# A change to a kernel

A Trainium2 kernel in Tile. Each change is traced through the code before it is run; then its result is given, and at the end why.

## The inputs

From the reference program:

~~~python
D_MODEL = 1024
BATCH = 1
SEQ = 1024
DEPTH = 1
CTX_LEN = 256
GRID_W = 64
EPS = 1e-6
ATT_HEADS = 8
ATT_KV_HEADS = 2
ATT_GROUP = ATT_HEADS // ATT_KV_HEADS
ATT_HEAD_DIM = 64
WINDOW = 128
ATT_BLOCK = 128
ROPE_BASE = 10000.0
ROPE_AXIS_DIM = ATT_HEAD_DIM // 2
ML_HEADS = 4
ML_V_DIM = 128
ML_QK_DIM = 64
ML_CHUNK = 64
ML_CONV = 3
ATT_WIDTH = ATT_HEADS * ATT_HEAD_DIM
ATT_KV_WIDTH = ATT_KV_HEADS * ATT_HEAD_DIM
ML_WIDTH = ML_HEADS * ML_V_DIM
ML_QK_WIDTH = ML_HEADS * ML_QK_DIM
ML_GATES = 4 * ML_HEADS
MIX_WIDTH = ATT_WIDTH + ML_WIDTH
FFN_HIDDEN = -(-8 * D_MODEL // (3 * 256)) * 256
COLS = (ATT_WIDTH, ATT_KV_WIDTH, ATT_KV_WIDTH, ML_QK_WIDTH, ML_QK_WIDTH, ML_WIDTH, ML_WIDTH, ML_GATES)
IN_WIDTH = sum(COLS)
SPLIT_AT = tuple(sum(COLS[:i + 1]) for i in range(len(COLS) - 1))
kernel_name = 'hymba_style_mlstm_swa_sandwich_adaln_block'
_drawn_inputs = setup_inputs
def setup_inputs(seed: int = 0) -> dict:
    key = jax.random.key(seed)
    ks = jax.random.split(key, 20)
    nrm = lambda k, shape, s: jax.random.normal(k, shape, jnp.float32) * s
    fgt = jnp.linspace(3.0, 6.0, ML_HEADS, dtype=jnp.float32)
    zh = jnp.zeros((ML_HEADS,), jnp.float32)
    gate_base = jnp.concatenate([zh, fgt, zh, fgt])
    return {
        'x': nrm(ks[0], (BATCH, SEQ, D_MODEL), 1.0),
        'c': nrm(ks[1], (BATCH, D_MODEL), 1.0),
        'ctx': nrm(ks[2], (BATCH, CTX_LEN, D_MODEL), 1.0),
        'c_ctx': nrm(ks[3], (D_MODEL,), 1.0),
        'w_ada': nrm(ks[4], (DEPTH, D_MODEL, 6 * D_MODEL), 0.5 * D_MODEL ** -0.5),
        'b_ada': nrm(ks[5], (DEPTH, 6 * D_MODEL), 0.02),
        'g_pre_mix': 1.0 + nrm(ks[6], (DEPTH, D_MODEL), 0.05),
        'w_in': nrm(ks[7], (DEPTH, D_MODEL, IN_WIDTH), D_MODEL ** -0.5),
        'w_conv_qk': nrm(ks[8], (DEPTH, ML_CONV, 2 * ML_QK_WIDTH), ML_CONV ** -0.5),
        'b_gates': gate_base[None, :] + nrm(ks[9], (DEPTH, ML_GATES), 0.1),
        'attn_sink': nrm(ks[10], (DEPTH, ATT_HEADS), 0.5),
        'g_mlstm_out': 1.0 + nrm(ks[11], (DEPTH, ML_WIDTH), 0.05),
        'w_out': nrm(ks[12], (DEPTH, MIX_WIDTH, D_MODEL), MIX_WIDTH ** -0.5),
        'g_post_mix': 1.0 + nrm(ks[13], (DEPTH, D_MODEL), 0.05),
        'g_pre_ffn': 1.0 + nrm(ks[14], (DEPTH, D_MODEL), 0.05),
        'w_ffn_in': nrm(ks[15], (DEPTH, D_MODEL, 2 * FFN_HIDDEN), D_MODEL ** -0.5),
        'w_ffn_out': nrm(ks[16], (DEPTH, FFN_HIDDEN, D_MODEL), FFN_HIDDEN ** -0.5),
        'g_post_ffn': 1.0 + nrm(ks[17], (DEPTH, D_MODEL), 0.05),
    }
def setup_inputs(seed=0):
    import zlib
    import numpy as np
    out = dict(_drawn_inputs(seed))
    spreads = {}
    factors = {'g_pre_mix': 2.849,
     'attn_sink': 64.0,
     'g_mlstm_out': 4.108,
     'g_post_mix': 3.656,
     'g_pre_ffn': 2.853,
     'g_post_ffn': 3.802}
    for name, (base, spread) in spreads.items():
        noise = np.random.default_rng([zlib.crc32(name.encode()), seed]).standard_normal(out[name].shape)
        drawn = base * np.exp(spread * noise) if base else spread * noise
        out[name] = __import__('jax').numpy.asarray(drawn.astype(out[name].dtype))
    for name, factor in factors.items():
        out[name] = (out[name] * factor).astype(out[name].dtype)
    return out
~~~

## The kernel

This version passes the check below. Parts that the changes do not touch are left out, as marked.

~~~python
from contextlib import ExitStack
import numpy as np
import concourse.bacc as bacc
import concourse.bass as bass
import concourse.tile as tile
from concourse import mybir
from concourse.bass_utils import run_bass_kernel_spmd
F32 = mybir.dt.float32
F32R = mybir.dt.float32r
AF = mybir.ActivationFunctionType
ALU = mybir.AluOpType
PSUM = bass.MemoryType.PSUM
ADD, SUB, MUL, MAX, MIN = ALU.add, ALU.subtract, ALU.mult, ALU.max, ALU.min
P = 128
D = 1024
KT = D // P
S = 1024
NT = S // P
L = 256
NC_ = L // P
H = 2816
HT = H // P
# ... lines 23 to 26 left out
CID, CUP, CLO, CSEL, CIND = 0, 128, 256, 384, 512
# ... lines 28 to 33 left out
def body(tc, x, ctx, vecs, bcv, bada, gqm, gqf, wada, ws1, ws2, wt, wout, wfi, wfo,
# ... lines 35 to 37 left out
    dma = nc.sync.dma_start
    def open_pool(name, bufs=1, side="left", space=None):
        kw = dict(name=name, bufs=bufs, reuse_waits="tile")
        if space is not None:
            kw["space"] = space
        else:
            kw["side"] = side
        p = tc.tile_pool(**kw)
        return p, p.__enter__()
    def close(p):
        p[0].__exit__(None, None, None)
    def split(hi, lo, raw):
        act.copy(hi, raw)
        dve.tensor_tensor(lo, raw, hi.bitcast(F32), SUB)
# ... lines 52 to 55 left out
    def mm3(ps, a, b, first, last, more=False):
        kw = dict(skip_group_check=more)
        pe.matmul(ps, a[0], b[0], start=first, stop=False, **kw)
        pe.matmul(ps, a[0], b[1], start=False, stop=False, **kw)
        pe.matmul(ps, a[1], b[0], start=False, stop=last, **kw)
    def bcast(ap_row, n=P):
        return ap_row.broadcast_to([n, ap_row.shape[-1]])
    def hcast(t, n=4, w=P):
        return t.rearrange("p (h o) -> p h o", o=1).broadcast_to([t.shape[0], n, w])
# ... lines 65 to 71 left out
    ones = c.tile([P, P], F32, name="ones")
    mF = c.tile([P, P], F32, name="mF")
    mB = c.tile([P, P], F32, name="mB")
    csil = c.tile([P, KT, 2], F32, name="csil")
    st = c.tile([P, 64], F32, name="st")
    scol = c.tile([P, 2, KT], F32, name="scol")
    hcol = c.tile([P, 2, KT], F32, name="hcol")
    sfc = c.tile([P, KT], F32, name="sfc")
    hfc = c.tile([P, KT], F32, name="hfc")
# ... lines 81 to 84 left out
    ident = cst[:, CID:CID + P]
# ... lines 86 to 91 left out
    gtm_d = tc.dram_tile([1, D], F32, name="gtm_d")
    rp = open_pool("R")
    def R(k, name, shape, dt=F32):
        t = rp[1].tile([P, RW], dt, name=name, tag=f"r{k}")
        n = int(np.prod(shape))
        v = t[:, 0:n]
        if len(shape) == 2:
            v = v.rearrange("p (a b) -> p a b", b=shape[1])
        elif len(shape) == 3:
            v = v.rearrange("p (a b c) -> p a b c", b=shape[1], c=shape[2])
        elif len(shape) == 4:
            v = v.rearrange("p (a b c d) -> p a b c d", b=shape[1], c=shape[2], d=shape[3])
        return v
# ... lines 105 to 116 left out
    hl = [htp[1].tile([P, 4, S], F32R, name=f"hl{i}") for i in range(2)]
# ... lines 118 to 124 left out
    a_d = tc.dram_tile([P, P], F32, name="a_d")
# ... lines 126 to 138 left out
    def rms_r(dst, ss):
        act.activation(dst, ss, AF.Sqrt, bias=epst, scale=1.0 / D)
        dve.reciprocal(dst, dst)
    def prep_a(i):
        j = i - NT
        xt = xts[i] = R(4 + i % 4, f"xt{i}", (D,))
# ... lines 145 to 150 left out
        xt = xts.pop(i)
        q, j = (0, i) if i < NT else (1, i - NT)
        hs, ls = (hh, hl) if i < NT else (ch, cl)
        tok = slice(j * P, (j + 1) * P)
        rw = hraw.pop(i)
        for b in range(2):
            pt = pa.tile([P, 4, P], F32, name="pt", tag="tp", bufs=2)
# ... lines 158 to 169 left out
        for kt in range(KT):
# ... lines 171 to 173 left out
                wh, wl = (w2_tile(p, kt // 2 % 2, f"wa{p}{sec}_{kt}")[:, 0:D] for p in "hl")
# ... lines 175 to 194 left out
        for kt in range(KT):
# ... lines 196 to 214 left out
        sl = slice((i - NT) * P, (i - NT + 1) * P)
        return ch[b][:, k, sl], cl[b][:, k, sl]
    def slab(i, n, wh, wl):
        ps = pa.tile([P, 512], F32, name="slab", tag="mm", bufs=4)
        for kt in range(KT):
# ... lines 220 to 225 left out
        ps = slab(i, 272, w1h, w1l)
# ... lines 227 to 253 left out
    def gates():
# ... lines 255 to 264 left out
        act.activation(tm, tm, AF.Ln, bias=one)
# ... lines 266 to 278 left out
        src = v[0]
        dve.tensor_copy(src[64:128, 0:128], u[64:128])
        for k in range(7):
            sh = 1 << k
            dst = cm[64:128] if k == 6 else v[(k + 1) % 2][64:128, 0:128]
            dve.tensor_tensor(dst, src[64:128, 0:128], src[64:128, sh:128 + sh], MAX)
            src = v[(k + 1) % 2]
# ... lines 286 to 302 left out
        act.activation(dc, c1, AF.Exp, bias=mc)
# ... lines 304 to 306 left out
        act.activation(win, aa, AF.Exp, bias=mc)
# ... lines 308 to 310 left out
        pt = pa.tile([P, 3, P], F32, name="pgt", tag="gx", bufs=2)
# ... lines 312 to 320 left out
    def rows_of(n, d):
        s_ = n + 2 if d == 0 else 9 - n
# ... lines 323 to 325 left out
    def ml_weights(n):
        wt_ = R(6 + n % 3, f"w{n}", (2, 4, P))
        for d in range(2):
            s_, r0 = rows_of(n, d)
# ... lines 330 to 337 left out
        ps = slab(i, 384, w2h, w2l)
# ... lines 339 to 368 left out
        ps = [pa.tile([P, 512], F32, name=f"t{j}_{i}", tag="mm", bufs=4) for i in range(3 if with_ctx else 2)]
        for kt in range(KT):
# ... lines 371 to 382 left out
    def conv(ps, w, dsts, scale):
        for seg, d in enumerate(dsts):
            n = L if seg else S
            rw = q2.tile([P, S + 2], F32, name="cr", tag="cr")
# ... lines 387 to 401 left out
    def rope(ps, dst, scale):
        a = q2.tile([P, S + 2], F32, name="ra", tag="cr")
        b = R(15, "rb", (S,))
        for i in range(2):
            sl = slice(i * 512, (i + 1) * 512)
# ... lines 407 to 411 left out
    acc = {}
# ... lines 413 to 422 left out
    def ada_rest2(sec):
        a = acc[sec]
        if sec == 2:
            gr = T(1, "gr")[0:1]
            dma(gr, gqm)
            for i in range(2):
                sl = slice(i * 512, (i + 1) * 512)
# ... lines 430 to 434 left out
        ps = pa.tile([P, KT], F32, name=f"ar{sec}", tag="gx", bufs=2)
        for kt in range(KT):
# ... lines 437 to 455 left out
    def state_step(d, s_):
# ... lines 457 to 461 left out
        kp = kps[d]
# ... lines 463 to 477 left out
    qds, qhl, prs, wo = {}, {}, {}, {}
# ... lines 479 to 490 left out
    def ml_queries(d, j):
        t = qpp[1].tile([P, NT, P], F32, name=f"qb{d}{j}", tag="qb", bufs=2)
        for hb in range(2):
            r = d * 64 + 8 + 2 * j + hb
            src = w_d[r:r + 29:4, :].rearrange("(o m) t -> o m t", o=1).broadcast_to([64, NT, P])
# ... lines 496 to 503 left out
    for j, name in enumerate(TILES):
# ... lines 505 to 508 left out
        ps = tproj(j, name in ("mk0", "mk1", "ak"))
# ... lines 510 to 514 left out
        elif name == "ak":
            kr, ks = R(6, "kr", (S,)), R(7, "ks", (S,))
# ... lines 517 to 519 left out
            th = T(0, "kth")
            for a, b, w, dst in ((kr, ks, S, slice(0, S)), (kc[:, 0:L], kc[:, L:2 * L], L, slice(S, S + L))):
# ... lines 522 to 524 left out
                for g in range(2):
                    act.copy(k2[g][0:64, dst], (b if g else a)[0:64])
                    lo = (a if g else b)[64:P]
# ... lines 528 to 542 left out
        if name == "aq3":
            close(p2)
            aqp = open_pool("attq")
# ... lines 546 to 551 left out
            pool.tensor_scalar(nsk, nsk, -1.0, 1.0, MUL, MUL)
# ... lines 553 to 555 left out
            qpp = open_pool("qb")
# ... lines 557 to 559 left out
        if 0 <= j - 3 < 9:
            s_ = j - 3
            if s_ >= 1 and s_ % 2 == 1:
                k = (s_ - 1) // 2
                cst_[k] = R(k, f"cs{k}", (2, 2, 2, 129))
            for d in range(2):
                state_step(d, s_)
    close(qpp)
    close(htp)
    close(psA)
# ... lines 570 to 576 stand in the diff
        return pb.tile([P, 4, P], F32, name="pt", tag="pt", bufs=3)
    wts, qps, hss = {}, {}, {}
    def ml_load(n):
        wts[n] = R((10, 12, 14)[n % 3], f"wl{n}", (2, 4, P))
        dma(wts[n].rearrange("p d h t -> p (d h t)"), w_dr[n])
        qps[n] = R((13, 15)[n % 2], f"qp{n}", (2, 2, P))
        for d in range(2):
            m = 7 - n if d else n
            dma(qps[n][:, d], q_dr[d, :, :, m * P:(m + 1) * P].rearrange("j p t -> p j t"))
        t = R((9, 11)[n % 2], f"hs{n}", (2, 4, P))
        dma(t[:, 1], so_d[:, :, n * P:(n + 1) * P].rearrange("h p t -> p h t"))
        hss[n] = t[:, 0], t[:, 1]
    def ml_scores(n):
        cols = slice(n * P, (n + 1) * P)
        wt_ = wts[n]
        pS = pb.tile([P, 1024], F32, name="s", tag="s", bufs=2)
        for j in range(2):
            for hb in range(2):
                r = slice(hb * 64, hb * 64 + 64)
                pe.matmul(pS[:, hb * 512 + j * P:hb * 512 + (j + 1) * P], mk[j][r, cols], mq[j][r, cols],
                          start=True, stop=True)
        for d in range(2):
            for hb in range(2):
                w = wt_[:, d, hb::2]
                dve.tensor_tensor(w, w, pS[:, hb * 512:hb * 512 + 2 * P].rearrange("p (j t) -> p j t", j=2), MUL)
    def ml_values(n, d, hb):
        wt_, qp_, hs = wts[n], qps[n], hss[n][0]
        s_, r0 = rows_of(n, d)
# ... lines 605 to 613 left out
        dve.scalar_tensor_tensor(dn, den, -1.0, dn, MUL, MAX)
        dve.reciprocal(dn, dn)
        for j in range(2):
            t = hs[:, 2 * j + hb]
            if d == 0:
                act.activation(t, pv[:, j, 0:128], AF.Copy, scale=dn[:, j:j + 1])
            else:
                dve.scalar_tensor_tensor(t, pv[:, j, 0:128], dn[:, j:j + 1], t, MUL, ADD)
    def ml_norm(n):
        hs = hss[n][0]
        sq = qa.tile([P, 4], F32, name="sq", tag="sq", bufs=2)
        for h in range(4):
            junk = qa.tile([P, P], mybir.dt.bfloat16, name="junk", tag="junk")
            act.activation(junk, hs[:, h], AF.Square, accum_out=sq[:, h:h + 1])
        act.activation(sq, sq, AF.Ln, bias=epst, scale=1.0 / 128)
        act.activation(sq, sq, AF.Exp, scale=-0.5)
        pool.tensor_tensor(hs, hs, hcast(sq), MUL)
    def ml_out(n):
        hs, so = hss.pop(n)
        pt = bank()
        for h in range(4):
            pe.transpose(pt[:, h, :], hs[:, h, :], ident)
# ... lines 636 to 642 stand in the diff
        wo[j] = h, l
    def blocks(n):
        kb0, kb1 = max(n - 1, 0), min(n + 1, NT - 1)
        return kb0, kb1, kb1 - kb0 + 1
    class Soft:
        def __init__(self, i):
            self.i = i
            self.n, self.g = items[i]
            self.pr = prs[i] = qa.tile([P, 4, PW], F32, name="pr_", tag="pr", bufs=3)
            sm = qa.tile([P, 2, 4], F32, name="sm", tag="sm", bufs=3)
            self.mn, self.l = sm[:, 0], sm[:, 1]
            pool.tensor_copy(self.pr[:, :, 0:1], nsk[:, 4 * self.g:4 * self.g + 4].rearrange("p (h o) -> p h o", o=1))
        def scores(self, h):
            n, g = self.n, self.g
            kb0, kb1, nb = blocks(n)
            w = nb * P + L
            m0 = 1 if n == 0 else 5 if n == NT - 1 else 0
            s0 = 512 - nb * P
            qh, ql = qhl[self.i]
            ps = pb.tile([P, 1024], F32, name="s", tag="s", bufs=2)
            for o, kc in ((ps[:, s0:512], slice(kb0 * P, (kb1 + 1) * P)), (ps[:, 512:512 + L], slice(S, S + L))):
                pe.matmul(o, qh[:, h, :], k2[g][:, kc], start=True, stop=False)
                pe.matmul(o, ql[:, h, :], k2[g][:, kc], start=False, stop=True)
            dve.tensor_tensor_reduce(out=self.pr[:, h, 1:w + 1], in0=ps[:, s0:s0 + w],
                                     in1=mask[:, m0:m0 + w // P].rearrange("p a b -> p (a b)"), scale=-1.0,
# ... lines 668 to 679 left out
    class Values:
# ... lines 681 to 687 left out
        def tr(self, t):
            pt = bank()
            for h in range(4):
                pe.transpose(pt[:, h, :], self.pr[:, h, 1 + t * P:1 + (t + 1) * P], ident)
            th = qa.tile([P, 4, P], F32R, name="th_", tag="pth", bufs=3)
# ... lines 693 to 695 left out
        def mm(self, t):
            vt = self.kb0 + t if t < self.nb else NT + t - self.nb
            v2 = av2[:, vt, 2 * self.g:2 * self.g + 2].rearrange("p a v -> p (a v)")
            th, tl = self.p.pop(t)
# ... lines 700 to 718 left out
    for i in range(NIT):
# ... lines 720 to 723 left out
        for k in (PLAN_ML if i < NT else PLAN).split():
# ... lines 725 to 733 left out
            elif op == "O":
                b.out()
            elif op == "A" and a:
                a.scores(n)
            elif op == "N" and a:
                a.norm(n)
            elif op == "V" and i < NT:
                ml_values(i, n // 2, n % 2)
            elif op == "x" and i < NT:
                ml_norm(i)
            elif op == "s" and i + 1 < NT:
                ml_scores(i + 1)
            elif op == "z" and 1 <= i <= NT:
                ml_out(i - 1)
            elif op == "l" and i > NT:
                wout_load(NIT - i)
    close(atp)
    close(aqp)
    close(akp)
    close(gp)
    close(vp)
    close(psB)
    psC = open_pool("psC", space=PSUM)
# ... lines 757 to 909 stand in the diff
        elif k == 2:
            s = tm_[p, "s"]
# ... lines 912 to 1096 stand in the diff
    c = np.zeros((P, NCONST), f)
    c[:, CID:CID + P] = np.eye(P, dtype=f)
    c[:, CUP:CUP + P] = np.triu(np.ones((P, P), f))
    c[:, CLO:CLO + P] = np.tril(np.ones((P, P), f))
    r = np.arange(P)
    head, slot, dr = r % 4, (r // 4) % 16, r // 64
    p = np.arange(P)
    c[:, CSEL:CSEL + P] = (head[:, None] % 2 == p[None, :] // 64)
    col = np.arange(64)
    cd, cs, cj = col // 32, (col // 2) % 16, col % 2
    c[:, CIND:CIND + 64] = ((dr[:, None] == cd) & (slot[:, None] == cs) & (head[:, None] // 2 == cj))
    tok = np.arange(S)
    inv = np.power(f(10000.0), -np.arange(16, dtype=f) / f(16)).astype(f)
    row, colp = (tok // 64).astype(f), (tok % 64).astype(f)
    cos, sin = np.zeros((P, S), f), np.zeros((P, S), f)
# ... lines 1112 to 1117 left out
def pack(i):
# ... lines 1119 to 1141 left out
    wo = a["w_out"][0]
    wop = np.stack([np.concatenate([wo[64 * j:64 * j + 64], wo[256 + 64 * j:256 + 64 * j + 64]], 0) for j in range(4)]
# ... lines 1144 to 1165 left out
~~~

## The check

Each version is built for the chip and then run in the instruction-level simulator with its race detector on. The run must end, and the outputs must be finite and agree with the reference within bounds. A version can fail by a data race, a semaphore race, a deadlock, NaN or inf, wrong values, a read of memory that it has not written, or a refusal by the build. The simulator fills memory that was never written with NaN and refuses most reads of bytes that still belong to an earlier tile. Tile gives a tile its slot at its first write; tiles of one tag take their slots in the order in which the code first writes them, while other ready work may be reordered; a deadlock over slots is found when the kernel is built. The race detector takes semaphore waits and drains, with what follows from them, as order. Queue order serves between TensorE's matmuls and transposes, except in the row-tile case below; on another engine it does not order a compute instruction's write after an earlier compute instruction's read, whatever the distance. It also counts as data races, when nothing orders them, two engines on one PSUM bank and 32-partition quadrant, reads included; two matmuls from different row tiles of one tiling mode into one bank and quadrant; and two Pool instructions in which different Q7 cores both read or both write the same 16 partitions, the cores being counted from each operand's start partition. A wait on an engine's compute instruction covers its earlier compute instructions. Most reads of SBUF or PSUM bytes last written under another tensor's name are refused, padding included.

## Change 1, to the kernel above

~~~diff
--- before.py
+++ after.py
@@ -570,7 +570,8 @@
     psB = open_pool("psB", space=PSUM)
     pb = psB[1]
     mixp = open_pool("mix", side="right")
-    mix = [mixp[1].tile([P, 8, P], F32, name=f"mix{n}") for n in range(NT)]
+    mixt = mixp[1].tile([P, NT, 8, P], F32, name="mix")
+    mix = [mixt[:, n] for n in range(NT)]
     atp = open_pool("att")
     qa = atp[1]
     def bank():
@@ -636,7 +637,7 @@
         dve.tensor_tensor(mix[n][:, 4:8, :], pt, so, MUL)
     def wout_load(j):
         h, l = R(2 * j, f"woh{j}", (D,), F32R), R(2 * j + 1, f"wol{j}", (D,), F32R)
-        raw = R(2 * j - 1, f"wor{j}", (D,)) if j else qc.tile([P, D], F32, name="wor0", tag="xt2", bufs=3)
+        raw = R(2 * j - 1, f"wor{j}", (D,)) if j else prp[1].tile([P, 2, D], F32, name="wor0", tag="wr", bufs=2)[:, 0]
         dma(raw, wout[j])
         act.copy(h, raw)
         (pool if j else dve).tensor_tensor(l, raw, h.bitcast(F32), SUB)
@@ -757,153 +758,213 @@
     pc = psC[1]
     prp = open_pool("pre")
     h2p = open_pool("h2")
-    bh = {x: [h2p[1].tile([P, 4, 512], F32R, name=f"b{x}{p}") for p in "hl"] for x in ("11", "21", "22")}
+    bh = {x: [h2p[1].tile([P, 4, 512], F32R, name=f"b{x}{p}", tag=f"b{x}{p}") for p in "hl"] for x in ("11", "21", "22")}
     pC = open_pool("pC")
     qc = pC[1]
-    GTm = qc.tile([P, D], F32, name="GTm")
     x1_d = tc.dram_tile([S, D], F32, name="x1_d")
     a_d = tc.dram_tile([HT, P, S], F32, name="a_d2")
+    s_d = tc.dram_tile([HT, P, S], F32, name="s_d")
+    NJ = HT // 2
+    tb_d = tc.dram_tile([NJ, P, 4, 512], F32, name="tb_d")
+    hid = [i // 2 + NJ * (i % 2) for i in range(HT)]
     wout_load(0)
-    dma(GTm, bcast(gtm_d))
-    def sub(out, a, b, eng=None):
-        (eng or dve).tensor_tensor(out, a, b, SUB)
-    def add(out, a, b, eng=None):
-        (eng or dve).tensor_tensor(out, a, b, ADD)
-    wops = {}
+    order = tc.manual_schedule()
+    order.__enter__()
+    def sub(out, a, b):
+        dve.tensor_tensor(out, a, b, SUB)
+    def add(out, a, b):
+        dve.tensor_tensor(out, a, b, ADD)
+    wops, raws, xts2, mhl, ops_, hx = {}, {}, {}, {}, {}, {}
+    def wload(p):
+        raws[p] = prp[1].tile([P, 2, KT, P], F32, name=f"wr{p}", tag="wr", bufs=2)
+        for h in range(2):
+            dma(raws[p][:, h], wfi[hid[p], h])
     def wgate(p, raw):
         w = prp[1].tile([P, 2, KT, P], F32R, name=f"wg{p}", tag="wg", bufs=3)
         split(w[:, 0], w[:, 1], raw)
         wops[p] = {"11": w[:, :, 0:4], "12": w[:, :, 4:8]}
-    def outproj(n):
-        ps = pc.tile([P, D], F32, name="op", tag="op", bufs=2)
-        xt = qc.tile([P, D], F32, name="xt2", tag="xt2", bufs=3)
-        dma(xt, x[n * P:(n + 1) * P])
-        for hf in (1, 0):
-            mh = qc.tile([P, 4, P], F32R, name="mh", tag="mh", bufs=2)
-            ml = qc.tile([P, 4, P], F32R, name="ml", tag="mlo", bufs=2)
-            split(mh, ml, mix[n][:, 4 * hf:4 * hf + 4, :])
-            for k in range(4):
-                j = 4 * hf + k
-                for i in range(2):
-                    sl = slice(i * 512, (i + 1) * 512)
-                    mm3(ps[:, sl], (mh[:, k], ml[:, k]), (wo[j][0][:, sl], wo[j][1][:, sl]), j == 4, j == 3)
-        return ps, xt
-    def outpost(n, ps, xt):
-        ss, r1, s2, r2 = (st[:, 20 + 4 * n + i:21 + 4 * n + i] for i in range(4))
-        t = qc.tile([P, D], F32, name="t2", tag="tmp", bufs=3)
-        act.activation(t, ps, AF.Square, accum_out=ss)
+    def wq4(p):
+        r = raws[p]
+        return r[:, 0, 0:4], r[:, 0, 4:8], r[:, 1, 0:4], r[:, 1, 4:8]
+    def wsum(p, x):
+        a11, a12, a21, a22 = wq4(p)
+        if x == "S3":
+            sub(a11, a11, a21)
+        elif x == "S1":
+            add(a21, a21, a22)
+        elif x == "S2":
+            sub(a22, a22, a11)
+        else:
+            sub(a12, a12, a22)
+    def xload(n):
+        t = xts2[n] = qc.tile([P, D], F32, name="xt2", tag="xt2", bufs=3)
+        dma(t, x[n * P:(n + 1) * P])
+    def mixsplit(n, hf):
+        h = qc.tile([P, 4, P], F32R, name="mh", tag="mh", bufs=2)
+        l = qc.tile([P, 4, P], F32R, name="ml", tag="mlo", bufs=2)
+        split(h, l, mix[n][:, 4 * hf:4 * hf + 4, :])
+        mhl[n, hf] = h, l
+    def omm(n, hf, ks):
+        if hf and 0 in ks:
+            ops_[n] = pc.tile([P, D], F32, name="op", tag="op", bufs=2)
+        h, l = mhl[n, hf]
+        for k in ks:
+            j = 4 * hf + k
+            for i in range(2):
+                sl = slice(i * 512, (i + 1) * 512)
+                mm3(ops_[n][:, sl], (h[:, k], l[:, k]), (wo[j][0][:, sl], wo[j][1][:, sl]), j == 4, j == 3)
+    def ocol(n):
+        return [st[:, 20 + 4 * n + i:21 + 4 * n + i] for i in range(4)]
+    def opost1(n):
+        ss, r1, _, _ = ocol(n)
+        t = hx[n] = qc.tile([P, D], F32, name="t2", tag="tmp", bufs=2)
+        act.activation(t, ops_[n], AF.Square, accum_out=ss)
         rms_r(r1, ss)
-        dve.scalar_tensor_tensor(t, ps, r1, GTm, MUL, MUL)
-        dve.tensor_tensor(xt, xt, t, ADD)
-        dma(x1_d[n * P:(n + 1) * P], xt)
-        act.activation(t, xt, AF.Square, accum_out=s2)
+        dve.scalar_tensor_tensor(t, ops_[n], r1, GTm, MUL, MUL)
+        add(xts2[n], xts2[n], t)
+    def opost2(n):
+        _, _, s2, r2 = ocol(n)
+        act.activation(hx[n], xts2[n], AF.Square, accum_out=s2)
         rms_r(r2, s2)
-        act.activation(t, xt, AF.Copy, scale=r2)
-        return t
-    rb, rt = {}, {}
-    def outtr(n, t):
-        half, i = n // 4, n % 4
-        tok = slice(i * P, (i + 1) * P)
-        r = mixp[1].tile([P, 2, 4, P], F32, name=f"rq{n}", tag=f"mix{n}")
-        (rt if half else rb)[i] = r
-        raws = []
+        act.activation(hx[n], xts2[n], AF.Copy, scale=r2)
+    def xstore(n):
+        dma(x1_d[n * P:(n + 1) * P], xts2[n])
+    def otr(n):
         for b in range(2):
-            pt = pc.tile([P, 4, P], F32, name="ptc", tag="tp", bufs=2)
+            pt = hx[n, b] = pc.tile([P, 4, P], F32, name="ptc", tag="tp", bufs=2)
             for k in range(4):
                 kk = 4 * b + k
-                pe.transpose(pt[:, k, :], t[:, kk * P:(kk + 1) * P], ident)
-            sl = slice(4 * b, 4 * b + 4)
-            rw = qc.tile([P, 4, P], F32, name="h2w", tag="h2w", bufs=2) if half else r[:, b]
-            dve.tensor_tensor(rw, pt, hcast(sfc[:, sl]), MUL)
-            dve.tensor_tensor(rw, rw, hcast(hfc[:, sl]), ADD)
-            if (half, b) != (1, 0):
-                o = bh[f"{b + 1}{half + 1}"]
-                split(o[0][:, :, tok], o[1][:, :, tok], rw)
-            raws.append(rw)
-        if half:
-            e = dve if i == 3 else pool
-            q11, q21 = rb[i][:, 0], rb[i][:, 1]
-            q12, q22 = raws
-            t1, t3 = r[:, 0], r[:, 1]
-            sub(t3, q22, q12, e)
-            sub(t1, q12, q11, e)
-            add(q11, t3, q11, e)
-            sub(q21, q21, q11, e)
+                pe.transpose(pt[:, k, :], hx[n][:, kk * P:(kk + 1) * P], ident)
+    def omod(n):
+        for kk in range(KT):
+            act.activation(mix[n][:, kk], hx[n, kk // 4][:, kk % 4], AF.Identity, scale=sfc[:, kk:kk + 1],
+                           bias=hfc[:, kk:kk + 1])
+    def bsplit(n, b):
+        half, i = n // 4, n % 4
+        o = bh[f"{b + 1}{half + 1}"]
+        tok = slice(i * P, (i + 1) * P)
+        split(o[0][:, :, tok], o[1][:, :, tok], mix[n][:, 4 * b:4 * b + 4])
+    def tsums(i):
+        q11, q21, q12, q22 = (mix[n][:, 4 * b:4 * b + 4] for n in (i, 4 + i) for b in range(2))
+        sub(q22, q22, q12)
+        sub(q12, q12, q11)
+        add(q11, q22, q11)
+        sub(q21, q21, q11)
+    def h2parts(n, step):
+        if n < 4:
+            bsplit(n, step)
+        elif step == 0:
+            bsplit(n, 1)
+        else:
+            tsums(n - 4)
     def mm_fi(ps, w, b, first):
         for k in range(4):
             mm3(ps, (w[:, 0, k], w[:, 1, k]), b[k], first and k == 0, k == 3, more=not first)
     def bop(x):
         return [(bh[x][0][:, k], bh[x][1][:, k]) for k in range(4)]
     xv, zb, tm_ = {}, {}, {}
-    def banks(p):
+    def fi1(p):
         if p == 2:
             xv[p] = [pc.tile([P, 512], F32, name=f"x2_{i}", tag="fp", bufs=2) for i in range(2)]
         else:
             t = pc.tile([P, D], F32, name=f"xv{p}", tag="op", bufs=2)
             xv[p] = [t[:, 0:512], t[:, 512:D]]
-    def fi1(p):
-        banks(p)
         mm_fi(xv[p][0], wops[p]["11"], bop("11"), True)
     def fi2(p):
         mm_fi(xv[p][1], wops[p]["12"], bop("21"), True)
-    ts = {}
+    th = {}
+    TSRC = {"T2": (8, 0, 0), "T1": (12, 4, 0), "T3": (0, 4, 4), "T4": (4, 0, 4)}
+    def tsplit(x, kp, i0, i1):
+        slot, n0, k0 = TSRC[x]
+        if (x, kp) not in th:
+            th[x, kp] = [R(slot + 2 * kp + p, f"t{x}{p}{kp}", (2, 512), F32R) for p in range(2)]
+        src = mixt[:, n0 + i0:n0 + i1, k0 + 2 * kp:k0 + 2 * kp + 2, :].rearrange("p i k t -> p k i t")
+        hi, lo = (o[:, :, i0 * P:i1 * P].rearrange("p k (i t) -> p k i t", t=P) for o in th[x, kp])
+        act.copy(hi, src)
+        dve.tensor_tensor(lo, src, hi.bitcast(F32), SUB)
+    def top(x):
+        return [(th[x, k // 2][0][:, k % 2], th[x, k // 2][1][:, k % 2]) for k in range(4)]
+    xload(0)
+    mixsplit(0, 1)
+    GTm = qc.tile([P, D], F32, name="GTm")
+    dma(GTm, bcast(gtm_d))
+    xload(1)
+    wload(0)
     for n in range(NT):
-        o = outproj(n)
-        if n >= 2:
-            outtr(n - 2, ts.pop(n - 2))
-        ts[n] = outpost(n, *o)
-        if n in (3, 4, 5):
-            raw = qc.tile([P, KT, P], F32, name="prr", tag="xt2", bufs=3)
-            dma(raw, wfi[n - 3, 0])
-            wgate(n - 3, raw)
-    outtr(NT - 2, ts.pop(NT - 2))
-    for p in range(3):
-        fi1(p)
-        fi2(p)
-        if p == 0:
-            outtr(NT - 1, ts.pop(NT - 1))
+        omm(n, 1, range(4))
+        if n:
+            opost1(n - 1)
+        mixsplit(n, 0)
+        if n > 1:
+            h2parts(n - 2, 0)
+        if n:
+            opost2(n - 1)
+            xstore(n - 1)
+        if n == 1:
+            wload(1)
+        if n + 2 < NT:
+            xload(n + 2)
+        if n > 1:
+            h2parts(n - 2, 1)
+        omm(n, 0, range(2))
+        if n + 1 < NT:
+            mixsplit(n + 1, 1)
+        if n:
+            otr(n - 1)
+            omod(n - 1)
+        omm(n, 0, range(2, 4))
+        if n in (3, 4):
+            wgate(n - 3, raws[n - 3][:, 0])
+        if n == 4:
+            g2 = qc.tile([P, KT, P], F32, name="g2", tag="xt2", bufs=3)
+            dma(g2, wfi[hid[2], 0])
+        if n == 5:
+            wgate(2, g2)
+            for x_ in ("S3", "S1"):
+                wsum(0, x_)
+        if n == 7:
+            for x_ in ("T2", "T1"):
+                for kp in range(2):
+                    tsplit(x_, kp, 0, 2)
+    N1 = NT - 1
+    fi1(0)
+    opost1(N1)
+    h2parts(N1 - 1, 0)
+    opost2(N1)
+    h2parts(N1 - 1, 1)
+    fi2(0)
+    xstore(N1)
+    fi1(1)
+    otr(N1)
     close(pC)
-    th = {}
-    def tsplit(x, slot, src):
-        th[x] = [[R(slot + 2 * kp + p, f"t{x}{p}{kp}", (2, 512), F32R) for p in range(2)] for kp in range(2)]
-        for i in range(4):
-            for kp in range(2):
-                split(*(th[x][kp][p][:, :, i * P:(i + 1) * P] for p in range(2)), src(i)[:, 2 * kp:2 * kp + 2])
-    for x, slot, src in (("T2", 8, lambda i: rb[i][:, 0]), ("T1", 12, lambda i: rt[i][:, 0]),
-                         ("T3", 0, lambda i: rt[i][:, 1]), ("T4", 4, lambda i: rb[i][:, 1])):
-        tsplit(x, slot, src)
-    def top(x):
-        return [(th[x][k // 2][0][:, k % 2], th[x][k // 2][1][:, k % 2]) for k in range(4)]
-    close(mixp)
-    gtp = open_pool("gt", side="right")
-    gacc = gtp[1].tile([P, D], F32, name="gacc")
     wq = open_pool("wq")
     qw = wq[1]
-    def wprep(p):
-        raw = qw.tile([P, 2, KT, P], F32, name=f"wr{p}", tag="wr", bufs=2)
-        for h in range(2):
-            dma(raw[:, h], wfi[p, h])
-        if p >= 3:
-            wgate(p, raw[:, 0])
-        a11, a12, a21, a22 = raw[:, 0, 0:4], raw[:, 0, 4:8], raw[:, 1, 0:4], raw[:, 1, 4:8]
-        sm = qw.tile([P, 4, 4, P], F32, name=f"sm{p}", tag="sm")
-        s3, s2, s1, s4 = (sm[:, i] for i in range(4))
-        sub(s3, a11, a21, pool)
-        sub(s2, a22, s3, pool)
-        add(s1, a21, a22, pool)
-        sub(s4, a12, s2, pool)
-        for x, src, nb in (("S2", s2, 2), ("S1", s1, 2), ("S3", s3, 1), ("22", a22, 1), ("S4", s4, 1)):
-            w = qw.tile([P, 2, 4, P], F32R, name=f"w{x}_{p}", tag=f"w{x}", bufs=nb)
-            split(w[:, 0], w[:, 1], src)
-            wops[p][x] = w
+    def wop(p, x):
+        w = qw.tile([P, 2, 4, P], F32R, name=f"w{x}_{p}", tag=f"w{x}", bufs=2 if x == "22" else 1)
+        split(w[:, 0], w[:, 1], wq4(p)[{"S3": 0, "S4": 1, "S1": 2, "S2": 3, "22": 3}[x]])
+        wops[p][x] = w
     def tmp(p, x):
-        t = qw.tile([P, 512], F32, name=f"e{x}{p}", tag=f"e{x}", bufs=2)
-        tm_[p, x] = t
-        return t
-    def fi_step(p, k):
+        tm_[p, x] = qw.tile([P, 512], F32, name=f"e{x}{p}", tag=f"e{x}", bufs=2 if x == "s" else 1)
+        return tm_[p, x]
+    def fm(p, k):
         w = wops[p]
-        if k in (1, 2) and p >= 3:
-            (fi1 if k == 1 else fi2)(p)
+        if k == 1:
+            return fi1(p)
+        if k == 2:
+            return fi2(p)
+        X = xv[p][0]
+        if k == 6:
+            mm_fi(X, w["S2"], top("T2"), False)
+        elif k == 5:
+            zb[p] = pc.tile([P, 4, P], F32, name=f"z{p}", tag="tp", bufs=2).rearrange("p a b -> p (a b)")
+            mm_fi(zb[p], w["S1"], top("T1"), True)
+        elif k == 7:
+            mm_fi(X, w["S3"], top("T3"), False)
+        elif k == 4:
+            mm_fi(X, w["22"], top("T4"), False)
+        else:
+            mm_fi(zb[p], w["S4"], bop("22"), False)
+    def fpost(p, k):
         X, V_ = xv[p]
         if k == 1:
             act.copy(tmp(p, "s"), X)
@@ -912,185 +973,386 @@
             add(s, s, V_)
             act.activation(s, s, AF.Silu)
         elif k == 6:
-            mm_fi(X, w["S2"], top("T2"), False)
             act.copy(tmp(p, "u"), X)
-        elif k == 5:
-            zb[p] = pc.tile([P, 4, P], F32, name=f"z{p}", tag="tp", bufs=2).rearrange("p a b -> p (a b)")
-            mm_fi(zb[p], w["S1"], top("T1"), True)
         elif k == 7:
-            mm_fi(X, w["S3"], top("T3"), False)
             v = tmp(p, "v")
             act.copy(v, X)
             add(v, v, zb[p])
         elif k == 4:
-            mm_fi(X, w["22"], top("T4"), False)
-            tm_[p, "a"] = qw.tile([P, S], F32, name=f"a{p}", tag="a", bufs=2)
+            tm_[p, "a"] = qw.tile([P, S], F32, name=f"a{p}", tag="a", bufs=3)
             dve.tensor_tensor(tm_[p, "a"][:, 0:512], tm_[p, "s"], X, MUL)
         elif k == 3:
-            mm_fi(zb[p], w["S4"], bop("22"), False)
-            u, a = tm_[p, "u"], tm_[p, "a"]
+            u = tm_[p, "u"]
             add(u, u, zb[p])
             act.activation(u, u, AF.Silu)
-            dve.tensor_tensor(a[:, 512:S], u, tm_[p, "v"], MUL)
-            dma(a_d[p], a)
-    def gtf_part(kt):
-        if kt == 0:
-            pool.memset(gacc, 0.0)
-            dma(gacc[0:1], bada[:, 5 * D:6 * D])
-        if kt < KT:
-            t = gtp[1].tile([P, D], F32, name=f"wf{kt}", tag="wf")
-            dma(t, wada[kt * P:(kt + 1) * P, 5 * D:6 * D])
-            dve.scalar_tensor_tensor(gacc, t, csil[:, kt, 0:1], gacc, MUL, ADD)
-        if kt == KT:
-            g = gtp[1].tile([P, D], F32, name="gqf", tag="wf")
-            dma(g, bcast(gqf))
-            for i in range(2):
-                sl = slice(i * 512, (i + 1) * 512)
-                ps = pc.tile([P, 512], F32, name=f"gtf{i}", tag="fp", bufs=2)
-                pe.matmul(ps, ones, gacc[:, sl], start=True, stop=True)
-                dve.tensor_tensor(gacc[:, sl], ps, g[:, sl], MUL)
-    seq = [(p, k) for p in range(3) for k in (1, 2)]
-    seq += [(0, 6), (0, 5), (0, 7), (1, 6), (0, 4), (0, 3), (1, 5), (1, 7), (2, 6), (1, 4), (1, 3), (2, 5), (2, 7),
-            (3, 1), (2, 4), (2, 3)]
-    for p in range(3, HT):
-        seq += [(p, 2), (p, 6), (p, 5), (p, 7)] + ([(p + 1, 1)] if p + 1 < HT else []) + [(p, 4), (p, 3)]
-    wprep(0)
-    for p, k in seq:
-        if k == 6 and p + 1 < HT:
-            wprep(p + 1)
-        fi_step(p, k)
-        if k == 3 and 4 <= p <= 4 + KT:
-            gtf_part(p - 4)
-    GTf = gacc
+    def fpost3(p):
+        dve.tensor_tensor(tm_[p, "a"][:, 512:S], tm_[p, "u"], tm_[p, "v"], MUL)
+    def astore(p):
+        if p % 2:
+            dma(a_d[hid[p]], tm_[p, "a"])
+        else:
+            dma(a_d[hid[p], :, 0:512], tm_[p, "a"][:, 0:512])
+    def aq4(j):
+        a1, a2 = tm_[2 * j, "a"], tm_[2 * j + 1, "a"]
+        return a1[:, 0:512], a1[:, 512:S], a2[:, 0:512], a2[:, 512:S]
+    def ssums_a(j):
+        a11, a21, a12, a22 = aq4(j)
+        sub(a11, a11, a21)
+        add(a21, a21, a22)
+    def ssums_b(j):
+        a11, a21, a12, a22 = aq4(j)
+        sub(a22, a22, a11)
+        sub(a12, a12, a22)
+    def sstore(j):
+        for i in range(2):
+            dma(s_d[hid[2 * j + i]], tm_[2 * j + i, "a"])
+    bt = {}
+    def bload(j):
+        t = bt[j] = qw.tile([P, 4, 512], F32, name=f"bt{j}", tag="bt")
+        dma(t[:, 2], wfo[j, :, 0:512])
+        dma(t[:, 1], wfo[j, :, 512:D])
+        dma(t[:, 3], wfo[j + NJ, :, 0:512])
+        dma(t[:, 0], wfo[j + NJ, :, 512:D])
+    def bsums(j, step):
+        b22, b12, b11, b21 = (bt[j][:, i] for i in range(4))
+        if step == 0:
+            sub(b22, b22, b12)
+            sub(b12, b12, b11)
+        elif step == 1:
+            add(b11, b22, b11)
+        else:
+            sub(b21, b21, b11)
+    gt = {}
+    def gload(k):
+        if k == 0:
+            gt["acc"] = gtp[1].tile([P, D], F32, name="gacc")
+            pool.memset(gt["acc"], 0.0)
+            dma(gt["acc"][0:1], bada[:, 5 * D:6 * D])
+        t = gt[k] = gtp[1].tile([P, D], F32, name=f"wf{k}", tag="wf")
+        dma(t, wada[k * P:(k + 1) * P, 5 * D:6 * D] if k < KT else bcast(gqf))
+    def gacc(k):
+        if k < KT:
+            dve.scalar_tensor_tensor(gt["acc"], gt[k], csil[:, k, 0:1], gt["acc"], MUL, ADD)
+            return
+        for i in range(2):
+            sl = slice(i * 512, (i + 1) * 512)
+            ps = pc.tile([P, 512], F32, name=f"gtf{i}", tag="fp", bufs=2)
+            pe.matmul(ps, ones, gt["acc"][:, sl], start=True, stop=True)
+            gt["p", i] = ps
+    def gmul():
+        for i in range(2):
+            sl = slice(i * 512, (i + 1) * 512)
+            dve.tensor_tensor(gt["acc"][:, sl], gt["p", i], gt[KT][:, sl], MUL)
+    def tsp(x, i0, i1):
+        for kp in range(2):
+            tsplit(x, kp, i0, i1)
+    def wsums(p, xs="S3 S1 S2 S4"):
+        for x in xs.split():
+            wsum(p, x)
+    fpost(0, 1)
+    wop(0, "22")
+    wsums(0, "S2 S4")
+    tsp("T2", 2, 3)
+    omod(N1)
+    fi2(1)
+    wop(0, "S2")
+    h2parts(N1, 0)
+    h2parts(N1, 1)
+    fi1(2)
+    tsp("T2", 3, 4)
+    tsp("T1", 2, 4)
+    wop(0, "S1")
+    fpost(1, 1)
+    fm(0, 6)
+    tsp("T3", 0, 4)
+    wop(0, "S3")
+    fm(0, 5)
+    fpost(0, 6)
+    fpost(0, 2)
+    fm(0, 7)
+    tsp("T4", 0, 4)
+    close(mixp)
+    gtp = open_pool("gt", side="right")
+    wop(1, "22")
+    fm(2, 2)
+    fpost(0, 7)
+    wop(0, "S4")
+    wload(2)
+    wsums(1)
+    fm(0, 4)
+    wop(1, "S2")
+    wop(1, "S1")
+    fm(0, 3)
+    fpost(0, 4)
+    wop(1, "S3")
+    fm(1, 6)
+    fpost(0, 3)
+    wop(1, "S4")
+    fpost3(0)
+    wload(3)
+    fpost(2, 1)
+    fm(1, 5)
+    fpost(1, 6)
+    fpost(1, 2)
+    astore(0)
+    fm(1, 7)
+    wop(2, "22")
+    wgate(3, raws[3][:, 0])
+    fm(3, 1)
+    fpost(1, 7)
+    wsums(2)
+    fm(1, 4)
+    wop(2, "S2")
+    fm(1, 3)
+    fpost(1, 4)
+    wop(2, "S1")
+    fm(2, 6)
+    fpost(1, 3)
+    wop(2, "S3")
+    fpost3(1)
+    wop(2, "S4")
+    wload(4)
+    fpost(3, 1)
+    fm(2, 5)
+    fpost(2, 6)
+    fpost(2, 2)
+    astore(1)
+    fm(2, 7)
+    wop(3, "22")
+    fm(3, 2)
+    fpost(2, 7)
+    wsums(3)
+    fm(2, 4)
+    ssums_a(0)
+    ssums_b(0)
+    wop(3, "S2")
+    fm(2, 3)
+    fpost(2, 4)
+    wop(3, "S1")
+    fm(3, 6)
+    fpost(2, 3)
+    wop(3, "S3")
+    fpost3(2)
+    wop(3, "S4")
+    sstore(0)
+    wload(5)
+    fm(3, 5)
+    fpost(3, 6)
+    fpost(3, 2)
+    astore(2)
+    wgate(4, raws[4][:, 0])
+    fm(3, 7)
+    wop(4, "22")
+    fm(4, 1)
+    fpost(3, 7)
+    wsums(4)
+    fm(3, 4)
+    wop(4, "S2")
+    fpost(4, 1)
+    fm(3, 3)
+    fpost(3, 4)
+    wop(4, "S1")
+    wop(4, "S3")
+    wgate(5, raws[5][:, 0])
+    wop(5, "22")
+    NQ = 7 * NJ
+    fraw, fopd = {}, {}
+    def fsrc(q):
+        s_, j = q // NJ + 1, q % NJ
+        lo, hi = slice(0, 512), slice(512, D)
+        a = {1: a_d[j][:, lo], 2: a_d[j + NJ][:, lo], 3: s_d[j][:, hi], 4: s_d[j + NJ][:, hi], 5: s_d[j][:, lo],
+             6: s_d[j + NJ][:, lo], 7: a_d[j + NJ][:, hi]}[s_]
+        b = {1: wfo[j][:, lo], 2: wfo[j + NJ][:, lo], 3: tb_d[j][:, 1], 4: tb_d[j][:, 2], 5: tb_d[j][:, 0],
+             6: wfo[j + NJ][:, hi], 7: tb_d[j][:, 3]}[s_]
+        return a, b
+    def fload(r):
+        if 2 * r >= NQ:
+            return
+        pool_, tag, n = ((prp, "wr", 2), (prp, "wr", 2), (wq, "bt", 1), (h2p, "b22h", 1))[r % 4]
+        t = pool_[1].tile([P, 2, 2, 512], F32, name=f"fr{r}", tag=tag, bufs=n)
+        for i in range(2):
+            if 2 * r + i < NQ:
+                fraw[2 * r + i] = t[:, i].rearrange("p a b -> p (a b)")
+                for k, s_ in enumerate(fsrc(2 * r + i)):
+                    dma(t[:, i, k], s_)
+    def fop(q):
+        if q >= NQ:
+            return
+        pool_, tag, n = ([(prp, "wg", 3)] * 3 + [(h2p, x, 1) for x in ("b11h", "b11l", "b21h", "b21l")])[q % 7]
+        o = pool_[1].tile([P, 2, D], F32R, name=f"fo{q}", tag=tag, bufs=n)
+        split(o[:, 0], o[:, 1], fraw.pop(q))
+        fopd[q] = o
+        if q % 2:
+            fload(q // 2 + 4)
+    def fmm(bk, q, m, last):
+        s_, j = q // NJ + 1, q % NJ
+        fresh = s_ in (1, 2, 3)
+        o = fopd[q]
+        t = slice(m * P, (m + 1) * P)
+        mm3(bk[m], (o[:, 0, t], o[:, 1, t]), (o[:, 0, 512:D], o[:, 1, 512:D]), fresh and j == 0, last, more=not fresh)
+    X4, Y4 = [], []
+    def fstep(q):
+        for m in range(4):
+            fmm(X4 if q // NJ + 1 not in (2, 3, 6) else Y4, q, m, False)
+    LAST = HT - 1
+    for p in range(4, HT):
+        j, k = p - 5, p - 5
+        end = p == LAST
+        fm(p, 2)
+        fpost(p - 1, 3)
+        wop(p, "S4")
+        fpost3(p - 1)
+        if p + 2 < HT:
+            wload(p + 2)
+        else:
+            fload(p + 2 - HT)
+        if p < LAST:
+            wsum(p + 1, "S3")
+        if 0 <= j - 1 < NJ:
+            dma(tb_d[j - 1], bt[j - 1])
+        if p % 2 and p > 4:
+            sstore(p // 2 - 1)
+        if k - 1 == KT:
+            gmul()
+        fm(p, 6)
+        fpost(p, 2)
+        if p < LAST:
+            wsums(p + 1, "S1 S2 S4")
+        astore(p - 1)
+        fm(p, 5)
+        fpost(p, 6)
+        if p < LAST:
+            wop(p + 1, "S2")
+        if p % 2 == 0:
+            ssums_a(p // 2 - 1)
+        if 0 <= k <= KT:
+            gload(k)
+        if p == HT - 2:
+            fload(2)
+        if end:
+            fop(1)
+        fm(p, 7)
+        if p < LAST:
+            wop(p + 1, "S1")
+        if 0 <= j < NJ:
+            bsums(j, 0)
+        if not end:
+            fm(p + 1, 1)
+        else:
+            X4 += [pc.tile([P, 512], F32, name=f"fx{i}", tag="fp", bufs=2) for i in range(2)]
+            t = pc.tile([P, D], F32, name="fx2", tag="op", bufs=2)
+            X4 += [t[:, 0:512], t[:, 512:D]]
+            fstep(0)
+        fpost(p, 7)
+        if p < LAST:
+            wop(p + 1, "S3")
+        if 0 <= j < NJ:
+            bsums(j, 1)
+        if end:
+            fop(2)
+        fm(p, 4)
+        if not end:
+            fpost(p + 1, 1)
+        if 0 <= j < NJ:
+            bsums(j, 2)
+        if 0 <= k <= KT:
+            gacc(k)
+        if p % 2 == 0:
+            ssums_b(p // 2 - 1)
+        if end:
+            fop(3)
+        fm(p, 3)
+        fpost(p, 4)
+        if p + 2 < HT:
+            wgate(p + 2, raws[p + 2][:, 0])
+            wop(p + 2, "22")
+        elif not end:
+            fop(0)
+        if 0 <= j + 1 < NJ:
+            bload(j + 1)
+    GTf = gt["acc"]
+    sv, uv, vv, cv = ([t[:, i] for k in s_ for t in [R(k, f"{n}{k}", (2, 512))] for i in range(2)]
+                      for n, s_ in (("s", (8, 9)), ("u", (10, 11)), ("v", (12, 13)), ("c", (14, 15))))
+    xres, later = {}, []
+    def fcol(n):
+        return [st[:, 20 + 4 * n + i:21 + 4 * n + i] for i in range(3)]
+    def half_done(n, c_, src, dst):
+        act.activation(qw.tile([P, 512], F32, name="jk", tag="es", bufs=2), src, AF.Square, accum_out=fcol(n)[c_])
+        dve.tensor_tensor(dst, src, GTf[:, c_ * 512:(c_ + 1) * 512], MUL)
+    def x1load(n):
+        xres[n] = R(n, f"xr{n}", (2, 512))
+        dma(xres[n].rearrange("p a b -> p (a b)"), x1_d[n * P:(n + 1) * P])
+    def row_done(n, parts):
+        s0, s1_, r = fcol(n)
+        dve.tensor_tensor(r, s0, s1_, ADD)
+        rms_r(r, r)
+        for c_, t in enumerate(parts):
+            dve.scalar_tensor_tensor(t, t, r, xres[n][:, c_], MUL, ADD)
+            dma(out[n * P:(n + 1) * P, c_ * 512:(c_ + 1) * 512], t)
+    def spost(s_, m):
+        s, u, v = sv[m], uv[m], vv[m]
+        if s_ == 1:
+            act.copy(s, X4[m])
+        elif s_ == 2:
+            add(s, s, Y4[m])
+            later.append(lambda: half_done(m, 0, s, s))
+        elif s_ == 4:
+            act.copy(u, X4[m])
+        elif s_ == 5:
+            act.copy(v, X4[m])
+            add(v, v, Y4[m])
+            later.append(lambda: half_done(4 + m, 1, v, v))
+        elif s_ == 6:
+            add(u, u, Y4[m])
+            later.append(lambda: (half_done(m, 1, u, u), row_done(m, (s, u))))
+        elif s_ == 7:
+            half_done(4 + m, 0, X4[m], cv[m])
+            row_done(4 + m, (cv[m], v))
+    LA = 4
+    for s_ in range(1, 8):
+        q0 = (s_ - 1) * NJ
+        KL = 4 if s_ == 7 else 2
+        if s_ == 2:
+            t = pc.tile([P, D], F32, name="fy0", tag="op", bufs=2)
+            Y4 += [t[:, 0:512], t[:, 512:D]]
+            Y4 += [pc.tile([P, 4, P], F32, name=f"fy{i}", tag="tp", bufs=2).rearrange("p a b -> p (a b)")
+                   for i in range(2)]
+        for j in range(NJ - KL):
+            q = q0 + j
+            fop(q + LA) if q else None
+            if q:
+                fstep(q)
+            if q == 0:
+                fpost(LAST, 3)
+                fop(4)
+                fpost3(LAST)
+                fload(3)
+            if q == 1:
+                astore(LAST)
+            if q == 4:
+                ssums_a(NJ - 1)
+            if q == 5:
+                ssums_b(NJ - 1)
+            if q == 7:
+                sstore(NJ - 1)
+            if s_ == 5 and j < 8:
+                x1load(j)
+            if later:
+                later.pop(0)()
+        for j in range(NJ - KL, NJ):
+            fop(q0 + j + LA)
+        bk = Y4 if s_ in (2, 3, 6) else X4
+        for m in range(4):
+            for j in range(NJ - KL, NJ):
+                fmm(bk, q0 + j, m, j == NJ - 1)
+            spost(s_, m)
+    order.__exit__(None, None, None)
+    close(gtp)
     close(wq)
     close(h2p)
     close(prp)
     close(rp)
     close(psC)
-    psD = open_pool("psD", space=PSUM)
-    ff = [psD[1].tile([P, 512], F32, name=f"ff{i}", tag=f"ff{i}") for i in range(8)]
-    pF = open_pool("pF")
-    qf = pF[1]
-    NJ = HT // 2
-    fo = {x: [qf.tile([P, 512], F32, name=f"f{x}_{j}", tag=f"{x}_{j}") for j in range(NJ)]
-          for x in ("b12", "a21", "b21", "a12")}
-    sv, uv, vv = (qf.tile([P, 4, 512], F32, name=n, tag=n) for n in ("sv", "uv", "vv"))
-    def ftmp(x, j, bufs=3):
-        return qf.tile([P, 512], F32, name=f"{x}{j}", tag=x, bufs=bufs)
-    fo |= {x: [qf.tile([P, 512], F32, name=f"f{x}_{j}", tag=f"{x}_{j}") for j in range(NJ)] for x in ("b11", "a11")}
-    def la(t, r, k, j):
-        dma(t, a_d[j + NJ * (k - 1), :, (r - 1) * 512:r * 512])
-        return t
-    def lb(t, k, c_, j):
-        dma(t, wfo[j + NJ * (k - 1), :, (c_ - 1) * 512:c_ * 512])
-        return t
-    fbanks = [[ff[i] for i in (6, 7, 2, 3)], [ff[i] for i in (4, 0, 1, 5)]]
-    X4, Y4 = fbanks
-    def fsrc(stage, j):
-        f = {x: fo[x][j] for x in fo}
-        if stage == 1:
-            return la(f["a11"], 1, 1, j), lb(f["b11"], 1, 1, j)
-        if stage == 2:
-            return la(f["a12"], 1, 2, j), lb(f["b21"], 2, 1, j)
-        if stage == 3:
-            la(f["a21"], 2, 1, j)
-            a22 = la(ftmp("ax", j), 2, 2, j)
-            lb(f["b12"], 1, 2, j)
-            s1, t1 = ftmp("sx", j, 2), ftmp("tx", j, 2)
-            add(s1, f["a21"], a22)
-            sub(t1, f["b12"], f["b11"])
-            sub(f["a11"], f["a11"], f["a21"], pool)
-            sub(f["a21"], a22, f["a11"], pool)
-            return s1, t1
-        if stage == 4:
-            b22 = lb(ftmp("bx", j), 2, 2, j)
-            sub(f["b12"], b22, f["b12"], pool)
-            add(f["b11"], f["b12"], f["b11"])
-            sub(f["b21"], f["b21"], f["b11"], pool)
-            return f["a21"], f["b11"]
-        if stage == 5:
-            return f["a11"], f["b12"]
-        if stage == 6:
-            sub(f["a12"], f["a12"], f["a21"], pool)
-            return f["a12"], lb(ftmp("bx", f"r{j}"), 2, 2, j)
-        return la(ftmp("ax", f"r{j}"), 2, 2, j), f["b21"]
-    spare = [f"a11_{j}" for j in range(NJ)] + [f"b12_{j}" for j in range(8, NJ)] + [f"b11_{j}" for j in range(8, NJ)]
-    def fops(stage, j):
-        a, b = fsrc(stage, j)
-        if stage == 7 and j >= NJ - 4:
-            q = 4 * (j - NJ + 4)
-            o = [qf.tile([P, 512], F32R, name=f"o{j}_{i}", tag=spare[q + i]) for i in range(4)]
-        else:
-            t = qf.tile([P, 4, 512], F32R, name=f"o{stage}_{j}", tag="o", bufs=3)
-            o = [t[:, i] for i in range(4)]
-        split(o[0], o[1], a)
-        split(o[2], o[3], b)
-        return o
-    def mm_fo(ps, o, m, first, last, fresh):
-        t = slice(m * P, (m + 1) * P)
-        mm3(ps, (o[0][:, t], o[1][:, t]), (o[2], o[3]), first, last, more=not fresh)
-    def fcol(n):
-        return (st[:, 20 + 4 * n + i:21 + 4 * n + i] for i in range(3))
-    def half_done(n, c_, src, dst):
-        j = qf.tile([P, 512], mybir.dt.bfloat16, name="jk", tag="jk", bufs=2)
-        act.activation(j, src, AF.Square, accum_out=list(fcol(n))[c_])
-        dve.tensor_tensor(dst, src, GTf[:, c_ * 512:(c_ + 1) * 512], MUL)
-    xres = {}
-    def xload(n):
-        b = "b11" if n < 4 else "b12"
-        for c_ in range(2):
-            t = xres[n, c_] = qf.tile([P, 512], F32, name=f"xr{n}_{c_}", tag=f"{b}_{2 * (n % 4) + c_}")
-            dma(t, x1_d[n * P:(n + 1) * P, c_ * 512:(c_ + 1) * 512])
-    def row_done(n, parts):
-        s0, s1_, r = fcol(n)
-        dve.tensor_tensor(r, s0, s1_, ADD)
-        rms_r(r, r)
-        for c_, t in enumerate(parts):
-            dve.scalar_tensor_tensor(t, t, r, xres[n, c_], MUL, ADD)
-            dma(out[n * P:(n + 1) * P, c_ * 512:(c_ + 1) * 512], t)
-    cl_ = {}
-    for stage in range(1, 8):
-        bk = Y4 if stage in (2, 3, 6) else X4
-        first = stage in (1, 2, 3)
-        KL = 4 if stage == 7 else 2
-        if stage == 6:
-            for n in range(4):
-                xload(n)
-        if stage == 7:
-            for n in range(4, 8):
-                xload(n)
-            cl_["c21"] = qf.tile([P, 4, 512], F32, name="c21", tag="sv")
-        for j in range(NJ - KL):
-            o = fops(stage, j)
-            for m in range(4):
-                mm_fo(bk[m], o, m, first and j == 0, False, first)
-        os_ = [fops(stage, j) for j in range(NJ - KL, NJ)]
-        for m in range(4):
-            for k in range(KL):
-                mm_fo(bk[m], os_[k], m, False, k == KL - 1, first)
-            s, u, v = sv[:, m], uv[:, m], vv[:, m]
-            if stage == 1:
-                act.copy(s, X4[m])
-            elif stage == 2:
-                add(s, s, Y4[m])
-                half_done(m, 0, s, s)
-            elif stage == 4:
-                act.copy(u, X4[m])
-            elif stage == 5:
-                act.copy(v, X4[m])
-                add(v, v, Y4[m])
-                half_done(4 + m, 1, v, v)
-            elif stage == 6:
-                add(u, u, Y4[m])
-                half_done(m, 1, u, u)
-                row_done(m, (s, u))
-            elif stage == 7:
-                y = cl_["c21"][:, m]
-                half_done(4 + m, 0, X4[m], y)
-                row_done(4 + m, (y, v))
-    close(pF)
-    close(gtp)
-    close(psD)
     close(cp)
 def _consts():
     f = np.float32
~~~

### Trace

1. Hunks in order.
- `mix` becomes one tile `mixt` [P, NT, 8, P] with per-n views.
- `wor0` moves from tag `xt2` to `prp` tag `wr`.
- The `bh` tiles get explicit tags.
- DRAM tiles `s_d` and `tb_d` are added, and `tc.manual_schedule()` is entered.
- Out-projection, h2 splitting and the FFN-in Strassen steps are hand interleaved. Weight sums are now in place in `raws[p]`, and T sums in place in `mixt`.
- FFN-out drops `psD`/`pF`. It takes operands from `wr`, `bt`, `b22h`, `wg`, `b11*`, `b21*` and PSUM banks from tags `fp`, `op`, `tp`.

2. Space.
- In the out-projection phase, old pools: mix 32, wg 24, h2 48, and pC 4+12+8+12+4=40 KiB.
- New: mix 32, wr+wg 40, h2 48, and pC 12+8+8+4=32. The rise is 8 KiB.
- FFN-in phase, old: wg 24, h2 48, wq 16+8+28+12+8=72, gt 8, which is 152.
- New: 40+48+wq(24+8+12+8=52)+8=148. The out-projection phase is 32+40+48+32=152.
- R and constants are common to both, so the new peak equals the old peak. It fits.

3. In-place weight sums: is a raw quadrant overwritten before its last reader?
- For p=0, `wgate(0)` at n=3 splits a11, a12. S3 and S1 are then formed at n=5.
- `wop(0, "22")` precedes `wsums(0, "S2 S4")`.
- S3=a11-a21, S1=a21+a22, but S1 overwrites a21 only after S3 used it. S2=a22-S3 and S4=a12-S2 match the old formulas.
- In the loop, `wop(p + 2, "22")` and `wgate(p + 2)` run one trip before `wsum(p + 1, "S3")` touches that raw. Values agree.

4. `wr` ring, two slots: wor0, wr0, wr1, wr2, and so on.
- `wload(1)` follows the wor0 split.
- `wload(2)` follows `wop(0, "S4")`, and `wload(3)` follows `wop(1, "S4")`.
- In the loop `wload(p + 2)` follows `wop(p, "S4")`, the last reader of raws[p].
- At p=20 and 21, `fload(0)` and `fload(1)` take the same places. Closed.

5. T sums and `bh`.
- `tsums` gives T3=q22-q12, T1=q12-q11, T2=T3+q11, T4=q21-T2, as before.
- `TSRC` points T2 at rows 0..3 k 0, T1 at rows 4..7 k 0, T3 at rows 4..7 k 4, T4 at rows 0..3 k 4. These match the storage.
- b22 is split before `tsums` overwrites it, because only b=1 is split, at step 0. The missing b=0 of half 1 is the unused "12". Closed.

6. `a` ring, three slots.
- At odd p, `sstore(p // 2 - 1)` releases a[p-3] before `fpost(p, 4)` allocates.
- At even p, the pair holding a[p-3] was stored one trip earlier. For a[3], `sstore(0)` precedes `fpost(3, 4)`.
- `astore(p - 1)` precedes `ssums_a`, so a_d gets raw halves. Even p stores only the low half, and stage 7 reads high halves only from `a_d[j + NJ]`, odd p. No unwritten DRAM is read.

7. FFN-out sources.
- s_d[j] holds a11-a21 and a21+a22. s_d[j+NJ] holds S4 low, S2 high.
- tb_d indices 1, 2, 0, 3 are T1, T2, T3, b21-T2. Each stage matches the removed `fsrc`.
- Stage 2's last source a_d[21] is stored at q=1, and `fload(10)` is called by `fop(13)`. s_d[10] is stored at q=7 and loaded by `fop(25)`. Written first.

8. Operand rings.
- `fop(q)` uses q mod 7: wg for 0..2, b11/b21 for 3..6. At most q..q+5 are live when KL=2, all distinct mod 7.
- wg: `fop(0)` at p=20 follows the last use of wg19. `fop(3)` at p=21 follows the last `fi1`.
- Raw tiles: `fload(4)` follows `fop(1)`, `fload(5)` follows `fop(3)`, `fload(6)` follows `fop(5)`. `fload(3)` on b22h comes after `fm(21, 3)`, its last reader. Closed.

9. PSUM.
- `op` for p+1 reuses p-1, last read by `fpost(p - 1, 4)`. X4 and Y4 take slots after the last posts of 20 and 21.
- X accumulates 11, 6, 7, 4, each copied by the printed post before the next write to X. The PSUM page in the Trainium skill allows synchronised partial-sum reads on the hardware; here step 1 on X ends with `stop`, the later steps carry `skip_group_check`, and one start per bank opens each group.
- X4 and Y4 use four distinct banks each, and `fresh` starts only at j=0. Closed.

10. `xt2` ring, three slots, written in order xt0..xt6, g2, xt7.
- At n=4 `g2` needs a slot, while xt4, xt5, xt6 are live. xt4 is released by `xstore(4)` at n=5, later in the code.
- Can this lock? `xstore(4)` needs only xt4 and the out-projection, not g2. g2's reader `wgate(2, g2)` comes after both. There is no data cycle. It would lock only if the code order were kept strictly on the SP queue. xt7 similarly waits for g2's last reader or for xt5's store at n=6, which needs neither.

11. `bt`, one slot.
- p=4 does `bload(0)`, p=5 sums it and calls `bload(1)`, and p=6 does `dma(tb_d[0], bt[0])`. So a later store in the code releases the slot for an earlier load.
- The store depends only on bsums(0). If ready work may pass blocked work, it goes first and the load follows. Again there is no data cycle, and locking depends on whether `manual_schedule` forbids overtaking, which the printed lines do not show.

12. Final rows.
- `x1load` puts eight rows in r0..r7 during stage 5, after T3/T4 ended. sv..cv take r8..r15 after T2/T1.
- `later` holds four entries, popped over nine trips, or seven in stage 7. Stage 6's row ends run in stage 7 with `xres` loaded. `ocol` and `fcol` share st columns, tracked by tile. Closed.

13. Weighing. Values, sources, space and banks close. The riskiest accesses are the `g2` and `bt` first writes, placed ahead of their releasing stores. If other ready work may be reordered inside `manual_schedule` too, they resolve, since `dma(tb_d[j - 1], bt[j - 1])` waits only for bsums. Strict code order would make the build report a slot deadlock instead. The forecast is a pass, with deadlock the one serious rival.

Verdict before the run: it passes the check (chance of passing: 56 in 100).

### Result

The version was refused by the build.

~~~text
ValueError: Not enough space for pool "wq" with 52 kb per partition, max_allocated=0 in MemoryType.SB. There was 33.625 kb per partition left
  Pool allocated at kernel.py:46
  line 1425, in kernel: body(tc, **args)
  line 1356, in body: close(cp)
  line 48, in close: p[0].__exit__(None, None, None)
~~~

## Why change 1 failed

Another version passed the same check. Against the failing version (the hunks that bear on the fault; 4 others are left out):

~~~diff
--- before.py
+++ after.py
@@ -979,7 +980,7 @@
             act.copy(v, X)
             add(v, v, zb[p])
         elif k == 4:
-            tm_[p, "a"] = qw.tile([P, S], F32, name=f"a{p}", tag="a", bufs=3)
+            tm_[p, "a"] = gtp[1].tile([P, S], F32, name=f"a{p}", tag="a", bufs=3)
             dve.tensor_tensor(tm_[p, "a"][:, 0:512], tm_[p, "s"], X, MUL)
         elif k == 3:
             u = tm_[p, "u"]
@@ -1008,7 +1009,7 @@
             dma(s_d[hid[2 * j + i]], tm_[2 * j + i, "a"])
     bt = {}
     def bload(j):
-        t = bt[j] = qw.tile([P, 4, 512], F32, name=f"bt{j}", tag="bt")
+        t = bt[j] = gtp[1].tile([P, 4, 512], F32, name=f"bt{j}", tag="bt")
         dma(t[:, 2], wfo[j, :, 0:512])
         dma(t[:, 1], wfo[j, :, 512:D])
         dma(t[:, 3], wfo[j + NJ, :, 0:512])
@@ -1168,7 +1169,7 @@
     def fload(r):
         if 2 * r >= NQ:
             return
-        pool_, tag, n = ((prp, "wr", 2), (prp, "wr", 2), (wq, "bt", 1), (h2p, "b22h", 1))[r % 4]
+        pool_, tag, n = ((prp, "wr", 2), (prp, "wr", 2), (gtp, "bt", 1), (h2p, "b22h", 1))[r % 4]
         t = pool_[1].tile([P, 2, 2, 512], F32, name=f"fr{r}", tag=tag, bufs=n)
         for i in range(2):
             if 2 * r + i < NQ:
~~~

The message comes from arithmetic. `wq = open_pool("wq")` now stands after `close(pC)` but before `close(mixp)`; the removed code closed `mixp` first. When `wq` is placed, `mixt` (32 KiB), `pre` (`wr` 16 + `wg` 24) and `h2` (48) are still held: 120 KiB besides the constants and R.

`wq` adds `a` 3×4 = 12, `bt` 8, the four sum operands 16, `w22` 8, and `es`, `eu`, `ev` 8: the 52 kb of the message. Only 33.625 were left, so it is 18.375 short. Besides the constants and R, the sum at that line is 172 KiB, against 152 in the old FFN-in phase.

The repair puts `a` and `bt` into `gtp`, with `fload` following. `wq` then needs 32 KiB, and `gt`, opened only after `close(mixp)`, holds 8 + 12 + 8 = 28 in the 32 that `mix` gave back. That cures the overflow: `a` and `bt` are first written after `mix` has gone.

The deciding rule is the message's: a pool must fit beside every pool still open. In the kernel before the change the same `close(mixp)`, placed ahead of `wq`, protected it.

On a chip. The build refuses this version, so no program exists and nothing reaches a chip.

The trace in hindsight. Step 2 failed. It wrote "40+48+wq(24+8+12+8=52)+8=148", taking `mix` as closed and `gt` as open when `wq` is placed. The printed order is `close(pC)`, `wq = open_pool("wq")`, and only later `close(mixp)` and `gtp = open_pool("gt", side="right")`. The sum there is 40 + 48 + 52 + 32 = 172, so "the new peak equals the old peak" and "It fits" were false. Step 13 repeats the error when it counts space among the things that close.

R makes it certain: `R(k, f"cs{k}", (2, 2, 2, 129))` takes 1032 words, so sixteen tags hold at least 64.5 KiB. With 172 that is 236.5, above the 224 KiB that the Trainium skill's SBUF page gives as active.

Step 2 also left out the old out-projection total, 144, against 152 now.

Steps 10 and 11 named a slot deadlock as the rival. For this version the message leaves that open, as the build stopped on space; the passing version, which differs in four more hunks not shown, built, so it has none.

To carry over. When a change moves a pool's opening ahead of another pool's close, add up every pool open at that line, in program order, instead of comparing the old phase totals.
